# A change to a kernel

A Trainium2 kernel in raw Bass. Each change is traced through the code before it is run; then its result is given, and at the end why.

## The inputs

From the reference program:

~~~python
D_MODEL = 1024
BATCH = 1
SEQ = 512
DEPTH = 2
CHUNK = 64
N_MIXERS = 2
N_A = (DEPTH + 1) // 2
N_B = DEPTH // 2
D_RNN = D_MODEL
RG_BLOCKS = 4
RG_BW = D_RNN // RG_BLOCKS
CONV_W = 4
RG_C = 8.0
SB_HEADS = 16
SB_HEAD_DIM = D_MODEL // SB_HEADS
Q_BLOCK = 128
D_FF = int(math.ceil(8 * D_MODEL / 3 / 256) * 256)
RMS_EPS = 1e-6
DEPTH_2 = 1
GRID_W = 64
HEAD_DIM = 64
NA_HEADS = 8
NA_KH_MAX = 8
NA_KW = 16
NA_QBLK = 16
NA_BAND = 2 * NA_KW
NA_W = NA_HEADS * HEAD_DIM
GQA_HEADS = 8
GQA_KV_HEADS = 2
GQA_QBLK = 128
ROPE_THETA = 10000.0
GQA_Q_W = GQA_HEADS * HEAD_DIM
GQA_KV_W = GQA_KV_HEADS * HEAD_DIM
MEM_TOKENS = 256
MEM_HEADS = 4
MEM_HEAD_DIM = 128
MEM_W = MEM_HEADS * MEM_HEAD_DIM
N_BRANCH = 3
BRANCH_WIDTH = 512
GATE_W = N_BRANCH * D_MODEL
IN_W = 3 * NA_W + GQA_Q_W + 2 * GQA_KV_W + MEM_W + GATE_W
N_EXPERTS = 16
EC_CAPACITY_FACTOR = 2
D_FF_EXPERT = 1024
LN_EPS = 1e-5
DN_ALPHA = (2 * DEPTH_2) ** 0.25
DN_BETA = (8 * DEPTH_2) ** -0.25
NEG_INF = -1e30
def setup_inputs(seed=0):
    out = dict(first_inputs(seed))
    for name, value in second_inputs(seed + 1).items():
        if name != "x":
            out[name + "_2"] = value
    return out
def setup_inputs(seed=0):
    import zlib
    import numpy as np
    out = dict(_drawn_inputs(seed))
    spreads = {}
    factors = {'norm_mix_g': 2.92,
     'a_b_r': 8.0,
     'a_b_i': 8.0,
     'b_gate_2': 8.0,
     'na_rpb_2': 29.273,
     'gqa_q_gain_2': 8.0,
     'gqa_k_gain_2': 8.0,
     'ln2_b_2': 2.75}
    for name, (base, spread) in spreads.items():
        noise = np.random.default_rng([zlib.crc32(name.encode()), seed]).standard_normal(out[name].shape)
        drawn = base * np.exp(spread * noise) if base else spread * noise
        out[name] = __import__('jax').numpy.asarray(drawn.astype(out[name].dtype))
    for name, factor in factors.items():
        out[name] = (out[name] * factor).astype(out[name].dtype)
    return out
~~~

## The kernel

This version passes the check below. Parts that the changes do not touch are left out, as marked.

~~~python
import math
from collections import namedtuple
from contextlib import ExitStack
import numpy as np
import concourse.bass as bass
from concourse import mybir
F = mybir.dt.float32
R = mybir.dt.float32r
B16 = mybir.dt.bfloat16
ALU = mybir.AluOpType
ACT = mybir.ActivationFunctionType
AX = mybir.AxisListType
T = 512
D = 1024
DC = 8
# ... lines 16 to 20 left out
NRAW = 6
NSPL = 3
AHEAD = 2
NE = 16
CAP = 64
NEARLY = 10
NRING = 15
ONCE = (10, 11, 17, 18)
# ... lines 29 to 34 stand in the diff
               ("lam", 8), ("bg", 24), ("qg", 1), ("kg", 1), ("l1g", 8), ("l1b", 8), ("l2g", 8),
               ("l2b", 8), ("eps", 2)):
    VEC[_n] = _at
    _at += _w
NVEC = _at
CST = {}
_at = 0
for _n, _w in (("ident", 128), ("ones", 128), ("bones", 128), ("anti", 128), ("tri", 128), ("nmask", 128),
# ... lines 43 to 50 left out
class Signal:
    def __init__(self, sem, known, step=1):
        self.sem, self.known, self.step, self.n, self.at = sem, known, step, 0, {}
    def did(self, *event):
        self.n += self.step
        self.at[event] = self.n
        return self.sem, self.step
    def also(self, *event):
        self.at[event] = self.n
# ... lines 60 to 63 left out
class Order:
    def __init__(self):
        self.steps, self.units, self.groups = [], [], {}
        self.bank, self.before = {}, {}
        self.free, self.freed = list(range(8)), {}
    def add(self, *step):
        self.steps.append(step)
    def claim(self, *key):
        b = self.free.pop(0)
        self.bank[key], self.before[key] = b, self.freed.get(b)
    def release(self, key, signal, *event):
        b = self.bank[key]
        assert b not in self.free
        self.freed[b] = (signal, event)
        self.free.append(b)
    def only(self, *which):
        self.free = list(which)
    def unit(self, name, idx, tiles):
        self.units.append((name, idx, tiles))
        return len(self.units) - 1
    def group(self, key, units, rhs, fresh=False, n=T, k0=0):
# ... lines 85 to 96 left out
    def lin(self, key, units, rhs, fresh=False, n=T, k0=0):
        self.group(key, units, rhs, fresh, n, k0)
        self.tiles(key, 0, self.groups[key].total)
    def lin_steps(self, key, units, rhs, done, fresh=False, n=T, size=4):
        self.group(key, units, rhs, fresh, n)
        total = self.groups[key].total
        for k in range(0, total, size):
            self.tiles(key, k, min(k + size, total))
            if k + size >= total:
                done()
            yield
    def last(self, key):
        return "g", *key
def step(gen, n=1):
    for _ in range(n):
        if gen is not None:
            next(gen, None)
# ... lines 114 to 256 left out
def rest(o, n):
    o.claim("rs", n)
    o.add("rest", n)
    o.release(("rs", n), "root", "rs", n)
# ... lines 261 to 263 left out
def ffn_order(o, layer, norm):
    for half in range(2):
        for f in range(FH):
            i = half * FH + f
            o.lin(("g", layer, i), [("wg", (layer, i), 8)], "h", fresh=i == 0)
            if i == 0:
                rest(o, norm - 1)
            o.lin(("u", layer, i), [("wu", (layer, i), 8)], "h")
            o.add("swiglu", layer, half, f)
            o.release(("g", layer, i), "scaled", "g", layer, i)
            o.release(("u", layer, i), "scaled", "u", layer, i)
        for c in range(DC):
            key = ("d", layer, half, c)
            o.lin(key, [("wd", (layer, half, c, slice(None), slice(0, 6)), 6),
                        ("wd", (layer, half, c, slice(None), slice(6, 11)), 5)], ("m", layer, half), fresh=c == 0)
            add_x(o, key, c)
            if half == 1:
                o.add("high", norm, c)
                o.add("low", norm, c)
# ... lines 283 to 298 stand in the diff
            def done(c=c):
                add_x(o, ("out", 1, c), c)
# ... lines 301 to 338 stand in the diff
        o.freed[b] = ("soft", ("t", DC - 1, b // 3))
    o.only(0, 1, 2, 3, 4, 5, 6, 7)
    for c in range(DC):
        key = ("out", 1, c)
        if c % 4 == 0:
            u = o.unit("wbo", (slice(c, c + 3, 2), slice(None), DC - 1), 2)
        if c % 2:
            o.lin(key, [("wbo", (c,), 8)], "o")
        else:
            key = ("out", 1, c, "last")
            o.lin(key, [Part(u, c % 4 // 2, 1, c % 4 == 2)], "o", fresh=c == 0, k0=DC - 1)
# ... lines 350 to 352 left out
def mixer2_order(o):
    o.claim("mask")
    o.claim("mask2")
# ... lines 356 to 367 left out
        o.bank[key], o.before[key] = b, obank[b]
    def release_out(key, signal, *event):
        obank[o.bank[key]] = (signal, event)
    def natural(key):
        o.claim(*key)
        o.add("natural", key)
        o.release(key, "turned", *key)
    def gate(g, d, size=4):
        def done():
# ... lines 377 to 380 left out
    def branch(g, d, size=4):
        def done():
# ... lines 383 to 387 left out
    def branches(g, size=4):
        for d in range(DC):
            yield from branch(g, d, size)
    def mem_query(h):
        def done():
# ... lines 393 to 401 left out
    def staged(groups, work, counts, lag=2, then=None, defer=False):
# ... lines 403 to 454 left out
    def rope(name, tile, size=4):
        def done():
# ... lines 457 to 478 left out
    def values_gq():
        def done():
# ... lines 481 to 530 left out
    def na_pair(c):
        def project():
            for i, name in enumerate(("nq", "nk", "nv")):
                def done(name=name):
# ... lines 535 to 593 left out
        o.freed[b] = obank[b]
# ... lines 595 to 599 left out
    for tb in range(4):
# ... lines 601 to 610 left out
def experts_order(o, us):
# ... lines 612 to 622 left out
    def turned(tb):
        def run():
            for h in range(2):
                o.claim("xt", tb, h)
            o.add("x_turn", tb)
            o.release(("xt", tb, 0), "xnat", tb)
            o.release(("xt", tb, 1), "route", "xt", tb)
        return run
    def logits(tb, a=0, b=DC):
# ... lines 632 to 674 left out
        for tb in tbs:
# ... lines 676 to 751 left out
        for tb in tbs:
# ... lines 753 to 761 left out
    for tb in range(3):
# ... lines 763 to 787 left out
    for tb in range(4):
# ... lines 789 to 807 left out
def program(nc, I, OUT, plan, stop=None):
    o = whole_order()
    S = {}
    with ExitStack() as ctx:
        def sb(name, shape, dt=F, cx=None):
            return (cx or ctx).enter_context(nc.sbuf_tensor(name, shape, dt))
        def signal(name, step=1):
            S[name] = Signal(ctx.enter_context(nc.semaphore("s_" + name)), plan[name] if plan is not None else None, step)
# ... lines 816 to 820 left out
        LC = sb("LC", [128, 16])
# ... lines 822 to 824 left out
        SM = sb("SM", [128, 16])
# ... lines 826 to 830 left out
        SA = sb("SA", [128, T], F, dense)
        HH = sb("HH", [128, DC, T], R, dense)
        HL = sb("HL", [128, DC, T], R, dense)
        RAW = [sb(f"RAW{i}", [128, 1024], F, dense) for i in range(NRAW)]
        WH = [sb(f"WH{i}", [128, 1024], R, dense) for i in range(NSPL)]
        WL = [sb(f"WL{i}", [128, 1024], R, dense) for i in range(NSPL)]
        GX = sb("GX", [128, 2, T], F, dense)
        ph = ExitStack()
# ... lines 839 to 845 left out
        XCH = [sb(f"XCH{i}", [128, T], R, ph) for i in range(4)]
        XCL = [sb(f"XCL{i}", [128, T], R, ph) for i in range(4)]
        GG = [sb(f"GG{i}", [128, T], F, ph) for i in range(2)]
        RI = [sb(f"RI{i}", [128, 2, T], F, ph) for i in range(2)]
# ... lines 850 to 853 left out
        TA = [sb(f"TA{i}", [128, 3, T], F, ph) for i in range(2)]
        ph.close()
        MH, ML, G1, S1, U1 = [None] * 2, [None] * 2, [None] * 2, [None] * 2, [None] * 2
        for l in range(2):
            ph = ExitStack()
            MH[l] = sb(f"MH{l}", [128, FH, T], R, ph)
            ML[l] = sb(f"ML{l}", [128, FH, T], R, ph)
            G1[l] = sb(f"G1{l}", [128, 2, T], F, ph)
            S1[l] = sb(f"S1{l}", [128, 2, T], F, ph)
            U1[l] = sb(f"U1{l}", [128, 2, T], F, ph)
            ph.close()
# ... lines 865 to 872 stand in the diff
        ph.close()
        ph = ExitStack()
        YP = [sb(f"YP{i}", [128, 2, 4, T], R, ph) for i in range(2)]
        ACC = sb("ACC", [128, DC, T], F, ph)
        HB = sb("HB", [128, 24], F, ph)
# ... lines 878 to 894 left out
        NV, BI = [None] * 2, [None] * 2
# ... lines 896 to 906 left out
        GH = sb("GH", [128, DC, T], R, ph)
        GL = sb("GL", [128, DC, T], R, ph)
# ... lines 909 to 947 left out
        SL = early + late + once + x_slots
# ... lines 949 to 951 left out
        SD = sb("SD", [128, 3, 4], F, px)
# ... lines 953 to 961 left out
        lin, red, att, tr, ex = (signal(n) for n in ("lin", "red", "att", "tr", "ex"))
        whs, hi, sq, root, gate, soft, prob, turn, silu, yout, xnat, lnx = (signal(n) for n in (
            "whs", "hi", "sq", "root", "gate", "soft", "prob", "turn", "silu", "yout", "xnat", "lnx"))
        wlo, summed, lo, rsv, scaled, conv, xup, turned, stick, smax, masked, gated, roped, route, xs, mul, ln = (
            signal(n) for n in ("wlo", "summed", "lo", "rsv", "scaled", "conv", "xup", "turned", "stick", "smax",
                                "masked", "gated", "roped", "route", "xs", "mul", "ln"))
        sa, pool, acc, xnl, back = (signal(n) for n in ("sa", "pool", "acc", "xnl", "back"))
        def vec(n, i=0):
# ... lines 970 to 975 stand in the diff
        MML = YP[1][:, 1, :, :].rearrange("p a (b n) -> p (a b) n", n=256)
        NQ = [AT[:, 2 - 2 * i:4 - 2 * i, :] for i in range(2)]
        KG, VG = AT[:, 0, :], AT[:, 1, :]
        ZG = [AT[:, 2, :], AT[:, 3, :]]
        FLOOR = PO[:, 0:8]
        RQ = {f"q{c}": AF[:, 8 * (c % 2):8 * (c % 2) + 8] for c in range(4)}
        ROPE = {"k": KG, "q0": ZG[0], "q1": ZG[1], "q2": ZG[0], "q3": ZG[1]}
        NT = [t[:, :].rearrange("p (j n) -> p j n", n=128) for t in (ST, SA)]
# ... lines 984 to 986 left out
        def bank(*key):
            return PS[:, o.bank[key], :]
# ... lines 989 to 996 left out
        def freed(*key):
            name, event = o.before[key]
            return S[name](*event)
# ... lines 1000 to 1015 left out
        def sp_program(e):
            e.dma_start(V[:, :], I["vec"]).then_inc(*d_vec.did())
            for u, (name, idx, nt) in enumerate(units):
                if u == 2:
                    e.wait_ge(*d_x[2]())
# ... lines 1021 to 1032 stand in the diff
                j = slot(i)
                if i == 0:
                    e.wait_ge(*lin(*o.last(("br", 0, DC - 1))))
                elif i == 7:
                    e.wait_ge(*lo("g", DC - 1))
                elif i == NEARLY - 1:
                    e.wait_ge(*gated("upto"))
                elif i == NEARLY:
                    e.wait_ge(*lin("mix", 3, 1))
# ... lines 1042 to 1048 left out
                else:
                    dst = SL[j][:, :].rearrange("p (e f n) -> p e f n", e=2, f=2)
                    e.dma_start(dst[:, 0], src[0]).then_inc(*d_slot[j].did(i, "first"))
                    e.dma_start(dst[:, 1], src[1]).then_inc(*d_slot[j].did(i))
# ... lines 1053 to 1058 left out
        def pool_program(e):
            e.memset(WM[:, :].bitcast(F), 1.0).then_inc(*pool.did("warm"))
            e.memset(ON[:, :], 1.0).then_inc(*pool.did("ones"))
            for i in range(2):
                e.memset(XB[i][:, 0:4], 0.0).then_inc(*pool.did("pad", i))
            for kind, *a in o.steps:
# ... lines 1065 to 1081 left out
                elif kind == "na_bias":
# ... lines 1083 to 1089 left out
                    for p in range(2):
                        for r in range(8):
                            src = bass.AP(I["rpb"].tensor, (2 * c + p) * 465 + 31 * r, [[1, 16], [31, 8], [1, 48]])
                            dst = BI[c % 2][16 * r:16 * r + 16, p, :].rearrange("i (a w) -> i a w", a=8)
                            e.dma_start(dst, src).then_inc(*d_bias[c % 2].did(c, p, r))
                elif kind == "na_mask":
                    c, cb = a
                    f = BAND[cb] - 16 * cb + 16
                    if c:
                        e.wait_ge(*tr("nt", c - 1, cb))
# ... lines 1100 to 1148 left out
        def act_program(e):
            for c in range(DC):
                e.dma_start(X[:, c, :], I["x"][:, c, :]).then_inc(*d_x[c].did())
            for kind, *a in o.steps:
# ... lines 1153 to 1156 left out
                elif kind == "high":
# ... lines 1158 to 1163 left out
                    if n:
                        if c >= 2:
                            e.wait_ge(*sa(n, c - 2))
                        e.activation(SQ[:, c % 2, :], X[:, c, :], ACT.Square).then_inc(*sq.did(n, c))
                elif kind == "squares":
# ... lines 1169 to 1172 left out
                    e.activation(SM[:, 0:1], vec("eps", 0), ACT.Sqrt).then_inc(*gate.did("lam", 3))
                elif kind == "rest":
                    n, = a
                    e.wait_ge(*red("rs", n))
                    e.activation(ST[:, :], bank("rs", n), ACT.Sqrt, bias=vec("eps", 0), scale=1.0 / D).then_inc(
                        *root.did("rs", n))
                elif kind == "taps":
                    c, = a
                    p, s = c % 2, c % 4
                    e.wait_ge(*scaled("x", c))
                    if c >= 4:
                        e.wait_ge(*pool("ix", c // 2 - 2, p))
                    e.activation(XC[s][:, :], XB[p][:, 4:T + 4], ACT.Identity, bias=vec("cb", c),
                                 scale=vec("cw", 24 + c)).then_inc(*gate.did("tap", c))
                elif kind == "x_high":
# ... lines 1188 to 1190 left out
                    if n >= 2:
                        e.wait_ge(*lin("ri", n - 2, 1, 1))
                    e.activation(XCH[s][:, :], XC[s][:, :], ACT.Copy).then_inc(*hi.did("xc", c))
                elif kind == "lam" and a[0] == 0:
# ... lines 1195 to 1197 left out
                    e.activation(LC[:, 8:16], LC[:, 8:16], ACT.Exp, scale=-1.0).then_inc(*gate.did("lam", 1))
                    e.wait_ge(*gate("lam", 1))
                    e.activation(LC[:, 8:16], LC[:, 8:16], ACT.Ln, bias=1.0).then_inc(*gate.did("lam", 2))
                elif kind == "sigmoid":
                    n, p, w = a
                    e.wait_ge(*lin("ri", n, p, w))
                    if n:
                        e.wait_ge(*pool("u", n - 1, p))
                    e.activation(RI[p][:, w, :], bank("ri", n, p, w), ACT.Sigmoid,
                                 bias=vec(("br", "bi")[w], 2 * n + p)).then_inc(*gate.did("ri", n, p, w))
                elif kind == "decay":
                    n, = a
                    for p in range(2):
                        c = 2 * n + p
                        if n:
                            e.wait_ge(*lo("y", c - 2))
# ... lines 1214 to 1216 left out
                        e.activation(TA[p][:, 0, :], RI[p][:, 0, :], ACT.Exp, scale=LC[:, c:c + 1]).then_inc(
                            *gate.did("a", n, p))
                        e.activation(TA[p][:, 1, :], RI[p][:, 0, :], ACT.Tanh, scale=LC[:, 8 + c:9 + c]).then_inc(
# ... lines 1220 to 1222 left out
                elif kind == "decay_root":
                    n, = a
                    for p in range(2):
                        e.wait_ge(*conv("max", n, p))
                        e.activation(TA[p][:, 2, :], TA[p][:, 2, :], ACT.Sqrt).then_inc(*gate.did("mult", n, p))
                elif kind == "gelu":
                    n, = a
                    for p in range(2):
                        e.wait_ge(*scaled("gt", 2 * n + p))
                        e.activation(GG[p][:, :], GG[p][:, :], ACT.Gelu_apprx_tanh).then_inc(*gate.did("gelu", n, p))
                elif kind == "scan_out":
                    n, = a
                    for p in range(2):
                        e.wait_ge(*conv("y", n, p))
                        e.activation(YH[:, 2 * n + p, :], TA[p][:, 1, :], ACT.Copy).then_inc(*hi.did("y", 2 * n + p))
                elif kind == "swiglu":
                    l, half, f = a
                    z, i = f % 2, half * FH + f
                    e.wait_ge(*scaled("g", l, i))
# ... lines 1242 to 1247 stand in the diff
                    for p in range(2):
                        e.activation(ZP[p][:, :], heads_bank(p)[:, 0:1280], ACT.Softplus).then_inc(*soft.did("p", c, p))
                elif kind == "weigh":
                    c, p = a
                    e.wait_ge(*stick("e", c, p))
                    e.activation(ZP[p][:, :], ZP[p][:, :], ACT.Exp).then_inc(*soft.did("w", c, p))
                elif kind == "turn_w":
                    c, p = a
                    e.wait_ge(*tr("w", c, p))
                    e.activation(WT[p][:, :], heads_bank(p)[:, 0:1280], ACT.Copy).then_inc(*soft.did("t", c, p))
                elif kind == "heads":
                    c, = a
                    e.wait_ge(*att("val", c))
                    e.activation(OH[:, c, :], bank("val", c), ACT.Copy).then_inc(*hi.did("o", c))
                elif kind == "mem_halves":
                    e.wait_ge(*d_mem())
                    for c in range(DC):
                        e.activation(MMH[:, c, :], MF[:, c, :], ACT.Copy).then_inc(*hi.did("mem", c))
                elif kind == "gate2":
                    g, d = a
                    G = ACC[:, d, :] if g == 2 else GX[:, d % 2, :]
                    e.wait_ge(*scaled("gate", g, d))
                    e.activation(G, G, ACT.Tanh, bias=HB[:, 8 * g + d:8 * g + d + 1], scale=0.5).then_inc(*gate.did("g", g, d))
# ... lines 1271 to 1279 left out
                elif kind == "mem_values":
                    h, = a
                    e.wait_ge(*att("mo", h))
                    e.activation(YP[0][:, 0, h, :], bank("mo", h), ACT.Copy).then_inc(*hi.did("b", 8 + h))
                elif kind == "rope_a":
                    name, = a
                    e.wait_ge(*scaled("rope", name))
                    e.activation(SQ[:, 0, :], ROPE[name], ACT.Square).then_inc(*sq.did("rope", name))
                elif kind == "rope_b":
                    name, = a
                    e.wait_ge(*red("rope", name))
                    e.activation(ST[:, :], bank("rope_n", name), ACT.Sqrt, bias=vec("eps", 0), scale=1.0 / 64).then_inc(
                        *root.did("rope", name))
                elif kind == "query":
                    name, = a
                    e.wait_ge(*lin(*o.last(("rope", name))))
                    if name in ("q2", "q3"):
                        e.wait_ge(*att("gs", int(name[1]) - 2, 3))
                    elif name == "q1":
                        e.wait_ge(*tr("vgn"))
                    e.activation(ROPE[name], bank("rope", name), ACT.Copy, scale=vec("qg")).then_inc(*root.did("raw", name))
                    e.activation(SQ[:, 0, :], bank("rope", name), ACT.Square).then_inc(*sq.did("rope", name))
                elif kind == "query_norm":
                    name, = a
                    e.wait_ge(*roped("sum", name))
                    e.activation(RQ[name], RQ[name], ACT.Sqrt).then_inc(*root.did("rope", name))
                elif kind == "gqa_score":
# ... lines 1307 to 1309 left out
                    for y in range(2):
                        if 4 * c + u >= 2:
                            e.wait_ge(*tr("gt2", *divmod(4 * c + u - 2, 4), y))
                        e.activation(PG[2 * k + y][:, :], bank("gs", c, u, y), ACT.Exp, bias=SM[:, 8 * k + 2 + y:8 * k + 3 + y],
                                     scale=RQ[f"q{c}"][:, 2 * u + y:2 * u + y + 1], accum_out=SM[:, 8 * k + 4 + y:8 * k + 5 + y]).then_inc(
# ... lines 1315 to 1356 left out
                elif kind == "norm":
                    n, tb = a
                    e.wait_ge(*ln("shift", n, tb))
                    e.activation(XF[:, tb, 0:512], bank(("mix", "fin")[n], tb, 0), ACT.Identity,
                                 bias=SD[:, 2, tb:tb + 1], scale=SD[:, 1, tb:tb + 1]).then_inc(*lnx.did("x", n, tb))
                    if n and tb % 2 == 0:
                        e.activation(XF[:, tb, 512:1024], bank("fin", tb, 1), ACT.Identity, bias=SD[:, 2, tb:tb + 1],
                                     scale=SD[:, 1, tb:tb + 1]).then_inc(*lnx.did("x", 1, tb, 1))
# ... lines 1365 to 1403 left out
                elif kind == "back":
# ... lines 1405 to 1409 left out
                    e.activation(HG[:, 512 * (c % 2):512 * (c % 2) + 512], bank("xr", c), ACT.Identity,
                                 bias=LC[:, 8 + c:9 + c], scale=LC[:, c:c + 1]).then_inc(*back.did(c))
# ... lines 1412 to 1429 left out
        def dve_split(e, u):
            n = units[u][2] * 128
            wh, wl, raw = WH[u % NSPL][:, 0:n], WL[u % NSPL][:, 0:n], RAW[u % NRAW][:, 0:n]
# ... lines 1433 to 1437 left out
        def dve_scaled(e, dst, src, done, event, m=1.0, r=None):
# ... lines 1439 to 1458 left out
        def dve_program(e):
            for kind, *a in o.steps:
# ... lines 1461 to 1471 left out
                elif kind == "squares":
                    for c in range(1, DC):
# ... lines 1474 to 1476 left out
                        e.tensor_tensor(SA[:, :], SA[:, :] if c > 1 else S0[:, 0, :], S0[:, c, :], ALU.add).then_inc(
                            *summed.did(c))
                elif kind == "rest":
                    n, = a
                    e.wait_ge(*root("rs", n))
                    e.reciprocal(RS[:, :], ST[:, :]).then_inc(*rsv.did(n))
                    e.wait_ge(*rsv(n))
# ... lines 1484 to 1536 left out
                elif kind == "add_x":
                    key, c, m = a
                    e.wait_ge(*lin(*o.last(key)))
# ... lines 1540 to 1544 left out
                elif kind == "swiglu":
# ... lines 1546 to 1548 left out
                    dve_scaled(e, U1[l][:, z, :], bank("u", l, i), o.last(("u", l, i)), ("u", l, i))
                    e.wait_ge(*scaled("u", l, i))
                    e.wait_ge(*silu("f", l, i))
                    e.tensor_tensor(U1[l][:, z, :], U1[l][:, z, :], S1[l][:, z, :], ALU.mult).then_inc(*mul.did("f", l, i))
                    dve_low(e, ML[l][:, f, :], U1[l][:, z, :], MH[l][:, f, :], "m", l, half, f)
# ... lines 1554 to 1567 stand in the diff
                    for i in range(4):
                        back = ZP[p][:, OFF[3 - i]:OFF[3 - i] + WID[3 - i]][:, ::-1]
                        e.tensor_tensor_scan(back, ones[:, 0:1].to_broadcast([128, WID[3 - i]]), back, 0.0, ALU.mult,
                                             ALU.add).then_inc(*stick.did("s", c, p, i))
                elif kind == "weigh":
# ... lines 1573 to 1576 left out
                elif kind == "heads":
                    c, = a
                    dve_low(e, OL[:, c, :], bank("val", c), OH[:, c, :], "o", c)
                elif kind == "m2_consts":
                    for n, (a0, w) in enumerate(((0, 512), (512, 256))):
                        e.wait_ge(*red("mask", n))
                        e.tensor_copy(cst("mask", a0, w), bank(("mask", "mask2")[n])[:, 0:w]).then_inc(
                            *gated.did("mask", n, "copy"))
                        if n == 1:
                            e.tensor_copy(LB[:, :], bank("mask2")[:, 256:272]).then_inc(*gated.did("lb"))
                            e.tensor_tensor(WRT[:, :, :], WRT[:, :, :],
                                            V[:, VEC["l1g"]:VEC["l1g"] + DC].unsqueeze(2).to_broadcast([128, DC, NE]),
                                            ALU.mult).then_inc(*scaled.did("router"))
# ... lines 1590 to 1607 left out
                elif kind == "mk":
                    h, = a
                    e.wait_ge(*lin(*o.last(("mk", h))))
                    e.tensor_copy(MKV[:, h, 0, :], bank("mk", h)[:, 0:256]).then_inc(*scaled.did("mk", h))
                elif kind == "mv":
                    h, = a
                    e.wait_ge(*lin(*o.last(("mv", h))))
                    if h >= 2:
                        e.wait_ge(*tr("mvn", h - 2))
                    e.tensor_copy(VT[:, h % 2, :], bank("mv", h)[:, 0:256]).then_inc(*scaled.did("mv", h))
                elif kind == "natural":
                    key, = a
                    e.wait_ge(*tr(*key))
                    if key[0] == "mvn":
                        e.tensor_copy(MKV[:, key[1], 1, :], bank(*key)[:, 0:256]).then_inc(*turned.did(*key))
                    elif key[0] == "vgn":
                        e.tensor_copy(VG, bank(*key)).then_inc(*turned.did(*key))
                    else:
                        _, c, j = key
                        e.tensor_copy(NV[c % 2][:, 512 * j:512 * j + 512], bank(*key)).then_inc(*turned.did(*key))
                elif kind == "gate2":
                    g, d = a
                    G = ACC[:, d, :] if g == 2 else GX[:, d % 2, :]
# ... lines 1631 to 1635 left out
                elif kind == "branch":
                    g, d = a
                    G = ACC[:, d, :] if g == 2 else GX[:, d % 2, :]
                    e.wait_ge(*gate("g", g, d))
                    e.wait_ge(*lin(*o.last(("br", g, d))))
# ... lines 1641 to 1916 left out
        def pe_tiles(e, key, k0, k1):
            g, k = o.groups[key], 0
            out = bank(*key)[:, 0:g.n]
            for u, first, nt, ends in g.units:
                wh, wl = WH[u % NSPL], WL[u % NSPL]
                for t in range(nt):
                    if k0 <= k < k1:
# ... lines 1924 to 1927 left out
                        xh, xl = pe_operand(e, g, key, g.k0 + k)
# ... lines 1929 to 1939 left out
        def pe_operand(e, g, key, k):
            if g.rhs == "h":
                if g.fresh:
                    e.wait_ge(*lo("h", {"x": 0, "g": 1 + 2 * key[1], "qkv": 2, "qm": 4}[key[0]], k))
                return HH[:, k, :], HL[:, k, :]
            if g.rhs == "y":
                if g.fresh:
                    e.wait_ge(*lo("y", k))
                return YH[:, k, :], YL[:, k, :]
            if g.rhs == "o":
                if g.fresh:
                    e.wait_ge(*lo("o", k))
                return OH[:, k, :], OL[:, k, :]
            if g.rhs == "mem":
                if g.fresh:
                    e.wait_ge(*lo("mem", k))
                return MMH[:, k, :], MML[:, k, :]
            if g.rhs == "g":
                if g.fresh:
                    e.wait_ge(*lo("g", k))
                return GH[:, k, :], GL[:, k, :]
            kind, l, *half = g.rhs if len(g.rhs) > 2 else (*g.rhs, None)
            if kind == "m":
                if g.fresh:
                    e.wait_ge(*lo("m", l, half[0], k))
                return MH[l][:, k, :], ML[l][:, k, :]
            if g.fresh:
                e.wait_ge(*lo("b", 4 * l + k))
            return YP[l % 2][:, 0, k, :], YP[l % 2][:, 1, k, :]
        def pe_turn(e, key, parts):
            for j, src in enumerate(parts):
                m = e.transpose(bank(*key)[:, 128 * j:128 * j + 128], src, ident)
                if j == len(parts) - 1:
                    m.then_inc(*tr.did(*key))
        def pe_program(e):
            for kind, *a in o.steps:
                if kind == "mm":
                    pe_tiles(e, *a)
                elif kind == "warm0":
# ... lines 1979 to 1981 left out
                    m.then_inc(*red.did("warm0"))
                elif kind == "rest":
                    n, = a
                    if n == 0:
                        e.wait_ge(*pool("ones"))
# ... lines 1987 to 1990 left out
                    e.wait_ge(*(sa(n, 7) if n else summed(7)))
                    e.matmul(bank("rs", n), ones if n else ON[:, :], SA[:, :], start=True, stop=True).then_inc(
                        *red.did("rs", n))
                elif kind == "gates":
                    n, u = a
                    e.wait_ge(*wlo("u", u))
                    wh, wl = WH[u % NSPL], WL[u % NSPL]
                    for p in range(2):
                        for w in range(2):
# ... lines 2000 to 2002 left out
                            for k in range(2):
                                m, s = (w * 2 + p) * 2 + k, 2 * (n % 2) + k
                                if p + w == 0:
                                    e.wait_ge(*lo("xc", 2 * n + k))
                                ws = slice(128 * m, 128 * m + 128)
                                e.matmul(out, wh[:, ws], XCH[s][:, :], start=k == 0, stop=False)
                                e.matmul(out, wh[:, ws], XCL[s][:, :], start=False, stop=False)
                                i = e.matmul(out, wl[:, ws], XCH[s][:, :], start=False, stop=k == 1)
                            i.then_inc(*lin.did("ri", n, p, w))
                    lin.also("u", u)
                elif kind == "m2_consts":
                    for n, (a0, w) in enumerate(((0, 512), (512, 256))):
                        if o.before[(("mask",), ("mask2",))[n]]:
                            e.wait_ge(*freed(("mask", "mask2")[n]))
                        m = e.matmul(bank(("mask", "mask2")[n])[:, 0:w], anti, cst("mask", a0, w), start=True, stop=True)
                        if n == 1:
                            for c in range(DC):
# ... lines 2020 to 2031 stand in the diff
                    for b in before:
                        if b:
                            e.wait_ge(*S[b[0]](*b[1]))
                    if c == 0:
                        e.wait_ge(*stick("consts"))
                    else:
                        e.wait_ge(*soft("t", c - 1, 1))
                    e.wait_ge(*scaled("qkv", c, 1))
                    for i in (2, 0, 1, 3):
                        f, n = OFF[3 - i], WID[3 - i]
                        for p in range(2):
                            r = slice(64 * p, 64 * p + 64)
                            e.matmul(heads_bank(p)[:, f:f + n], QK[z][r, 0, 128 * i:128 * i + 128], QK[z][r, 1, 0:n],
                                     start=i != 0, stop=False, skip_group_check=True)
                    for i in (2, 0, 1, 3):
                        f = OFF[3 - i] + 128 * i
                        for p in range(2):
                            m = e.matmul(heads_bank(p)[:, f:f + 128], IB[:, 128:256], IB[:, 0:128], start=False,
                                         stop=True, skip_group_check=True)
                    m.then_inc(*att.did("sc", c))
                elif kind == "turn_w":
                    c, p = a
                    e.wait_ge(*soft("w", c, p))
                    for i in range(4):
                        for j in range(i + 1):
                            f, t = OFF[3 - i] + 128 * j, OFF[j] + 128 * (i - j)
                            m = e.transpose(heads_bank(p)[:, t:t + 128], ZP[p][:, f:f + 128], ident)
                    m.then_inc(*tr.did("w", c, p))
                elif kind == "values":
# ... lines 2061 to 2071 stand in the diff
                    key, = a
                    e.wait_ge(*freed(*key))
                    if key[0] == "mvn":
                        h = key[1]
                        e.wait_ge(*scaled("mv", h))
                        pe_turn(e, key, [VT[:, h % 2, 0:128], VT[:, h % 2, 128:256]])
                    elif key[0] == "vgn":
                        e.wait_ge(*scaled("vg"))
                        pe_turn(e, key, [ZG[1][:, 128 * j:128 * j + 128] for j in range(4)])
                    else:
                        _, c, j = key
                        e.wait_ge(*scaled("nv", c))
                        pe_turn(e, key, [NB[:, cb, 128 * hf:128 * hf + 128] for cb in (2 * j, 2 * j + 1) for hf in range(2)])
                elif kind == "mem_score":
                    h, u, k = a
                    e.wait_ge(*freed("ms", h, u))
                    e.wait_ge(*scaled("qm", h))
                    e.wait_ge(*scaled("mk", h))
# ... lines 2090 to 2096 left out
                elif kind == "mem_values":
# ... lines 2098 to 2100 left out
                    e.wait_ge(*turned("mvn", h))
# ... lines 2102 to 2111 left out
                elif kind == "floor":
# ... lines 2113 to 2116 left out
                    m.then_inc(*red.did("floor"))
                elif kind == "query_norm":
# ... lines 2119 to 2124 left out
                    m.then_inc(*red.did("rope", name))
                elif kind == "rope_c":
                    name, = a
                    e.wait_ge(*freed("rope_s", name))
                    e.wait_ge(*(roped("n", name) if name == "k" else root("raw", name)))
# ... lines 2130 to 2197 left out
                elif kind == "mix":
                    k, u, tbs = a
                    wh, wl = WH[u % NSPL], WL[u % NSPL]
# ... lines 2201 to 2203 left out
                    for tb in tbs:
                        xh, xl = (G[:, k, 128 * tb:128 * tb + 128] for G in (GH, GL))
# ... lines 2206 to 2264 left out
                elif kind == "places":
# ... lines 2266 to 2271 left out
                    for j in range(1, 4):
                        e.matmul(pos[:, :, 16 * j:64], UT[:, 128:256], ch[:, :, 0:64 - 16 * j], start=False, stop=False,
                                 skip_group_check=True)
# ... lines 2275 to 2449 left out
def _layout(a):
    f = {k: np.asarray(v) for k, v in a.items()}
    col = lambda v: np.ascontiguousarray(v.reshape(-1, 128).T)
    vec = np.zeros((128, NVEC), np.float32)
# ... lines 2454 to 2492 left out
        "wout": _tiles(f["a_w_out"][0]),
# ... lines 2494 to 2496 left out
        "wqkv": _tiles(f["b_w_qkv"][0]),
# ... lines 2498 to 2522 left out
~~~

## The check

Each version is built for the chip and then run in the instruction-level simulator with its race detector on. The run must end, and the outputs must be finite and agree with the reference within bounds. A version can fail by a data race, a semaphore race, a deadlock, NaN or inf, wrong values, a read of memory that it has not written, or a refusal by the build. The simulator fills memory that was never written with NaN and refuses most reads of bytes that still belong to an earlier tile. The race detector takes semaphore waits and drains, with what follows from them, as order. Queue order serves between TensorE's matmuls and transposes, except in the row-tile case below; on another engine it does not order a compute instruction's write after an earlier compute instruction's read, whatever the distance. It also counts as data races, when nothing orders them, two engines on one PSUM bank and 32-partition quadrant, reads included; two matmuls from different row tiles of one tiling mode into one bank and quadrant; and two Pool instructions in which different Q7 cores both read or both write the same 16 partitions, the cores being counted from each operand's start partition. A wait on an engine's compute instruction covers its earlier compute instructions. Most reads of SBUF or PSUM bytes last written under another tensor's name are refused, padding included.

## Change 1, to the kernel above

~~~diff
--- before.py
+++ after.py
@@ -29,6 +29,7 @@
 NBACK = 4
 NGATE = 4
 NWARM = 21
+NNAT = 8
 VEC = {}
 _at = 0
 for _n, _w in (("gmix", 16), ("gffn", 16), ("gfin", 8), ("cw", 32), ("cb", 8), ("br", 8), ("bi", 8),
@@ -283,16 +284,12 @@
 def sb_order(o):
     def project():
         for c in range(DC):
-            for i in range(3):
+            for i in range(2):
                 def done(c=c, i=i):
-                    if c == 0 and i == 0:
-                        rest(o, 2)
                     o.add("qkv", c, i)
                     o.release(("qkv", c, i), "scaled", "qkv", c, i)
-                work = o.lin_steps(("qkv", c, i), [("wqkv", (8 * i + c,), 8)], "h", done, fresh=c + i == 0, size=2)
+                work = o.lin_steps(("qkv", c, i), [("wqkv", (8 * i + c,), 8)], "h", done, size=2)
                 step(work)
-                if c and i == 0:
-                    natural(c - 1)
                 yield
                 yield from work
         for c in range(0, DC, 2):
@@ -301,38 +298,49 @@
             work = o.lin_steps(("out", 1, c), [("wbo", (c, slice(None), slice(0, DC - 1)), DC - 1)], "o", done,
                                fresh=c == 0, size=2)
             step(work)
-            if c == 0:
-                natural(DC - 1)
             yield
             yield from work
-    def natural(c):
-        o.claim("vn", c)
-        o.add("vn", c)
-        o.release(("vn", c), "turned", "vn", c)
+    def by_token(g):
+        for tb in range(4):
+            o.claim("vt", g, tb)
+        for j in range(4):
+            u = o.unit("wqkv", (slice(16 + 4 * g, 20 + 4 * g), slice(None), slice(2 * j, 2 * j + 2)), 8)
+            o.add("split", u + AHEAD)
+            o.add("vt", g, j, u)
+        if g == 0:
+            o.claim("rst")
+            o.add("rest_t")
+            o.release(("rst",), "root", "rest_t")
+            rest(o, 2)
+        for tb in range(4):
+            o.add("vt_out", g, tb)
+            o.release(("vt", g, tb), ("lo", "hi")[tb % 2], "vt", g, tb)
     def values(c):
         o.claim("val", c)
         o.add("values", c)
         o.add("heads", c)
         o.release(("val", c), "lo", "o", c)
     o.add("sb_consts")
+    for g in range(NNAT // 4):
+        by_token(g)
     at = [o.freed.get(b) for b in range(6)]
     o.only(6, 7)
     fill = project()
-    step(fill, 13)
+    step(fill, 9)
     for c in range(DC):
         o.add("scores", c, at if c == 0 else [])
         o.add("stick", c, 0)
         if c:
             values(c - 1)
         o.add("weigh", c, 0)
-        step(fill, 3)
+        step(fill, 2)
         o.add("stick", c, 1)
         o.add("weigh", c, 1)
         step(fill, 2)
         o.add("turn_w", c, 0)
         step(fill, 2)
         o.add("turn_w", c, 1)
-        step(fill, 5)
+        step(fill, 6 if c == DC - 1 else 2)
     values(DC - 1)
     finish(fill)
     for b in range(6):
@@ -865,8 +873,8 @@
         ph = ExitStack()
         OH = sb("OH", [128, DC, T], R, ph)
         OL = sb("OL", [128, DC, T], R, ph)
-        QK = [sb(f"QK{i}", [128, 3, T], F, ph) for i in range(2)]
-        VN = [sb(f"VN{i}", [128, T], F, ph) for i in range(2)]
+        QK = [sb(f"QK{i}", [128, 2, T], F, ph) for i in range(2)]
+        VA = sb("VA", [128, NNAT // 4, 4, 512], F, ph)
         ZP = [sb(f"ZP{i}", [128, 1280], F, ph) for i in range(2)]
         WT = [sb(f"WT{i}", [128, 1280], F, ph) for i in range(2)]
         IB = sb("IB", [128, 256], B16, ph)
@@ -970,6 +978,7 @@
             return V[:, VEC[n] + i:VEC[n] + i + 1]
         def cst(n, a=0, w=128):
             return C[:, CST[n] + a:CST[n] + a + w]
+        RT = SM[:, 0:4]
         ident, ones, bones, anti = cst("ident"), cst("ones"), cst("bones"), cst("anti")
         MF = AT[:, :, :].rearrange("p a (b n) -> p (a b) n", n=256)
         MMH = YP[1][:, 0, :, :].rearrange("p a (b n) -> p (a b) n", n=256)
@@ -1021,12 +1030,13 @@
                 if u >= NRAW:
                     e.wait_ge(*wlo("u", u - NRAW))
                 src = I[name][idx]
+                by_k = name == "wqkv" and len(idx) == 3
                 if name in ("wbo", "w2o") and len(idx) == 3 and isinstance(idx[2], int):
                     src = src.rearrange("c p n -> p c n")
-                elif name == "wout" and isinstance(idx[0], slice):
+                elif by_k or name == "wout" and isinstance(idx[0], slice):
                     src = src.rearrange("c p a n -> p c a n")
                 dst = RAW[u % NRAW][:, 0:nt * 128]
-                dst = (dst.rearrange("p (c a b) -> p c a b", c=4, a=2) if name == "wout" and isinstance(idx[0], slice)
+                dst = (dst.rearrange("p (c a b) -> p c a b", c=4, a=2) if by_k or name == "wout" and isinstance(idx[0], slice)
                        else dst.rearrange("p (a b) -> p a b", a=nt))
                 e.dma_start(dst, src).then_inc(*d_raw[u % NRAW].did(u))
             for i, src in enumerate(loads):
@@ -1242,6 +1252,16 @@
                     e.activation(S1[l][:, z, :], G1[l][:, z, :], ACT.Silu).then_inc(*silu.did("f", l, i))
                     e.wait_ge(*mul("f", l, i))
                     e.activation(MH[l][:, f, :], U1[l][:, z, :], ACT.Copy).then_inc(*hi.did("m", l, half, f))
+                elif kind == "rest_t":
+                    e.wait_ge(*red("rest_t"))
+                    e.activation(RT, bank("rst")[:, 0:4], ACT.Sqrt, bias=vec("eps", 0), scale=1.0 / D).then_inc(
+                        *root.did("rest_t"))
+                elif kind == "vt_out" and a[1] % 2:
+                    g, tb = a
+                    e.wait_ge(*lin("vt", g, tb))
+                    e.wait_ge(*rsv("rest_t"))
+                    e.activation(VA[:, g, tb, :], bank("vt", g, tb), ACT.Copy, scale=RT[:, tb:tb + 1]).then_inc(
+                        *hi.did("vt", g, tb))
                 elif kind == "scores":
                     c, _ = a
                     e.wait_ge(*att("sc", c))
@@ -1554,14 +1574,19 @@
                 elif kind == "sb_consts":
                     e.tensor_copy(IB[:, 0:128], ident).then_inc(*stick.did("ident"))
                     e.tensor_copy(IB[:, 128:256], cst("nmask")).then_inc(*stick.did("consts"))
+                elif kind == "rest_t":
+                    e.wait_ge(*root("rest_t"))
+                    e.reciprocal(RT, RT).then_inc(*rsv.did("rest_t"))
+                    e.wait_ge(*rsv("rest_t"))
+                elif kind == "vt_out" and a[1] % 2 == 0:
+                    g, tb = a
+                    e.wait_ge(*lin("vt", g, tb))
+                    e.tensor_scalar(VA[:, g, tb, :], bank("vt", g, tb), RT[:, tb:tb + 1], None, ALU.mult).then_inc(
+                        *lo.did("vt", g, tb))
                 elif kind == "qkv":
                     c, i = a
                     dve_scaled(e, QK[c % 2][:, i, :], bank("qkv", c, i), o.last(("qkv", c, i)), ("qkv", c, i),
                                0.125 if i == 0 else 1.0)
-                elif kind == "vn":
-                    c, = a
-                    e.wait_ge(*tr("vn", c))
-                    e.tensor_copy(VN[c % 2][:, :], bank("vn", c)).then_inc(*turned.did("vn", c))
                 elif kind == "stick":
                     c, p = a
                     e.wait_ge(*soft("p", c, p))
@@ -2020,12 +2045,34 @@
                                 m = e.matmul(bank("mask2")[:, 256:272], vec("l1b", c).to_broadcast([128, 128]),
                                              WRT[:, c, :], start=c == 0, stop=c == DC - 1, skip_group_check=True)
                         m.then_inc(*red.did("mask", n))
-                elif kind == "vn":
-                    c, = a
-                    z = c % 2
-                    e.wait_ge(*freed("vn", c))
-                    e.wait_ge(*scaled("qkv", c, 2))
-                    pe_turn(e, ("vn", c), [QK[z][:, 2, 128 * j:128 * j + 128] for j in range(4)])
+                elif kind == "vt":
+                    g, j, u = a
+                    e.wait_ge(*wlo("u", u))
+                    for k in (2 * j, 2 * j + 1):
+                        wh, wl = (W[u % NSPL][:, :].rearrange("p (c a b) -> p a c b", c=4, a=2)[:, k % 2] for W in (WH, WL))
+                        if g == 0:
+                            e.wait_ge(*lo("h", 2, k))
+                        for tb in range(4):
+                            if k == 0 and o.before["vt", g, tb]:
+                                e.wait_ge(*freed("vt", g, tb))
+                            xh, xl = (H[:, k, 128 * tb:128 * tb + 128] for H in (HH, HL))
+                            e.matmul(bank("vt", g, tb), xh, wh, start=k == 0, stop=False)
+                            e.matmul(bank("vt", g, tb), xh, wl, start=False, stop=False)
+                            m = e.matmul(bank("vt", g, tb), xl, wh, start=False, stop=k == DC - 1)
+                            if k == DC - 1:
+                                m.then_inc(*lin.did("vt", g, tb))
+                    if j < 3:
+                        m.then_inc(*lin.did("u", u))
+                    else:
+                        lin.also("u", u)
+                elif kind == "rest_t":
+                    if o.before["rst",]:
+                        e.wait_ge(*freed("rst"))
+                    e.wait_ge(*sa(2, 7))
+                    for tb in range(4):
+                        m = e.matmul(bank("rst")[:, tb:tb + 1], SA[:, 128 * tb:128 * tb + 128], ones[:, 0:1], start=True,
+                                     stop=True, skip_group_check=True)
+                    m.then_inc(*red.did("rest_t"))
                 elif kind == "scores":
                     c, before = a
                     z = c % 2
@@ -2061,11 +2108,13 @@
                     c, = a
                     e.wait_ge(*freed("val", c))
                     e.wait_ge(*soft("t", c, 1))
-                    e.wait_ge(*turned("vn", c))
+                    if c % 4 == 0:
+                        e.wait_ge(*lo("vt", c // 4, 2))
+                        e.wait_ge(*hi("vt", c // 4, 3))
                     for j in range(4):
                         for p in range(2):
-                            r = 128 * j + 64 * p
-                            m = e.matmul(bank("val", c)[64 * p:64 * p + 64, 128 * j:512], VN[c % 2][:, r:r + 64],
+                            r = 128 * (c % 4) + 64 * p
+                            m = e.matmul(bank("val", c)[64 * p:64 * p + 64, 128 * j:512], VA[:, c // 4, j, r:r + 64],
                                          WT[p][:, OFF[j]:OFF[j] + WID[j]], start=j == 0, stop=j == 3, skip_group_check=True)
                     m.then_inc(*att.did("val", c))
                 elif kind == "natural":
~~~

### Trace

1. Hunks in order.
   - `NNAT = 8` is a new constant.
   - `project` loops `range(2)` and drops `fresh` and the inner `rest`. Both `natural` hooks and the `vn` steps go.
   - `by_token` claims four banks `vt` per g, plus bank `rst`, and adds four eight-tile units per g.
   - The `fill` counts change.
   - QK shrinks from 3 to 2 planes. VN (4 KiB) becomes VA, `[128, 2, 4, 512]` F (16 KiB).
   - `RT = SM[:, 0:4]`.
   - The SP load gains `by_k`.
   - ACT gains `rest_t` and odd `vt_out`. DVE gains `rest_t` and even `vt_out`, and loses `vn`.
   - PE gains `vt` and `rest_t`, loses `vn`. `values` reads VA under new waits.

2. Weights load. `I["wqkv"][(8*i+c,)]` is one column tile of eight k-tiles. The new idx for g=0, j=0 is `(slice(16, 20), slice(None), slice(0, 2))`, giving [4, 128, 2, 128]. It is rearranged to p c a n and meets `dst` "p (c a b)" with c=4, a=2, b=128. Tiles 16..23 are V, since i=2 used 8*2+c. g=1, j=3 takes columns 20..23 and k 6, 7, all in range. Old entries have `len(idx) == 1`, so they keep their path. Shapes agree on both sides.

3. Ring of split weights. Does every `("u", u)` get one event? For j<3, `m` is the tb=3, odd-k matmul and `lin.did("u", u)` attaches to it. There k is at most 5, so the inner `then_inc` never fires on that instruction. For j=3, k=7 fires `lin.did("vt", g, tb)` for tb 0..3, then `lin.also("u", u)` takes the tb=3 count. Split u+2 precedes use of u, and units are created in consumption order, because `project` starts only after `by_token`. PE waits `wlo("u", u)` before reading. The slot waits in `dve_split` are left out.

4. Arithmetic of `vt`. `xh` is HH[:, k, 128 tokens] as stationary; `wh` is [128, 4, 128] at k%2, moving 512 columns. The output is [128 tokens, 512], one full bank. The sum is xh·wh + xh·wl + xl·wh, with start only on k=0's first matmul and stop on k=7's last. Four groups interleave, but in four separate banks, so no `start` clears another's bits. The moving operand is three-dimensional against a two-dimensional output; the element counts are equal at 512. Both operands are R, as in `gates`.

5. Is the removed `fresh` missed? It waited `lo("h", 2, k)` for k 0..7. `vt` with g=0 waits the same event for each k on PE, ahead of every qkv matmul on that queue. The wait has moved, not vanished.

6. Token scale. SA[:, 128tb..] as lhsT against `ones[:, 0:1]` gives one per-token sum in column tb. Each column uses `start=True` in one bank; the PSUM page says such a start clears bits, not data, and nothing accumulates afterwards. PE waits `sa(2, 7)`. ACT waits `red("rest_t")`, writes RT; DVE waits `root("rest_t")`, inverts in place, waits its own `rsv("rest_t")`, and ACT's odd copies wait it too. So the same-engine read of a fresh scalar, which the Trainium skill's VectorE page warns about, is fenced. The scale is 1/D with eps, as in `rest`. V formerly used m = 1.0, so no 0.125 is due.

7. Could SA be overwritten under the `rest_t` matmuls? The next norm's squares come from ACT's `sq(3, c)`, issued after ACT waited `red("rest_t")`. PE has finished those reads by then, whichever engine adds into SA.

8. Banks. Say g=0 claims b0..b3, `rst` b4, `rs` b5, releasing 4, 5, 0..3. g=1 takes b6, b7, b4, b5. PE waits `freed("vt", g, tb)` at k=0; b4's event is `root("rest_t")`, after ACT's read, and b5's is `root("rs", 2)`. The `rst` claim also waits its predecessor. `vt_out` releases by "lo" for tb 0, 2 (DVE) and "hi" for 1, 3 (ACT), matching who reads. `at` is taken afterwards, so `scores` 0 waits for the last readers of banks 0..5, and qkv claims 6 and 7 carry their own `before`.

9. Fill counts. Eight tiles at size 2 give 4 yields per i: 8 per c, formerly 12. The first call advances 9, finishing c=0 and starting c=1. Each c then takes 2+2+2+2 = 8, so before `scores` c there are 9+8c ≥ 8c+8: QK is complete. At c=4 that is 41, needing 40. At c=7 it is 65 of 64, so step 65 started out 0 with k=0, 1. c=7 takes 2+2+2+6 = 12, as the old 3+2+2+5 did. Out's k=6 tile is step 68, after `values(6)` and its `heads`. Within two banks, one open group plus one `val` always fits.

10. QK reuse. qkv(c+1) overwrites the plane read by scores c-1. DVE has executed `stick` c, waiting `soft("p", c, 0)`, which follows `att("sc", c)`. So PE's reads are done; no dropped `vn` wait carried this. What `dve_scaled` itself waits is left out.

11. VA's bytes. In the phase, OH and OL take 32 KiB, QK 8, so VA is 40..56 KiB. Under it, MH/ML end at 44 KiB (FH is 11), then G1 44..48, S1 48..52, U1 52..56. Are their readers finished before DVE or ACT writes VA? ML is read by PE before `vt`, and both writers wait `lin("vt", g, tb)`. The U1, S1 and G1 readers lead to `lo("m", ...)`, which PE waited before the down matmuls. Ordered for both writers. ZP, WT and IB shift by 8 KiB to end near 76.5 KiB; the full total cannot be formed, nor the lines that place later tensors.

12. `values`. c=0 reads VA[:, 0, j, 64p..], c=5 reads VA[:, 1, j, 128+64p..], c=7 ends at 512. These equal the former transposed columns. Waits at c=0 and c=4 are `lo("vt", g, 2)` and `hi("vt", g, 3)`; each covers that engine's earlier copy (tb 0, tb 1). c=1..3 follow on the PE queue. All bytes are written under VA's own name. An ACT `Copy` with a pointer scale already appears in `query`, and `tensor_scalar` reads one PSUM input, which is legal.

13. RT shares SM with an earlier ACT write, `SM[:, 0:1]`, and with later GQA columns. The earlier write precedes many ACT-to-PE-to-ACT waits; the later ones follow a whole ffn.

14. Weighing. No fault emerges. The riskiest new access is the write of VA over FFN 0's ML, G1, S1 and U1, closed by `e.wait_ge(*lin("vt", g, tb))`. Remaining doubt lies in unseen lines: later tensors' placement, SBUF total, and any stale event reference. The forecast is a pass.

Verdict before the run: it passes the check (chance of passing: 82 in 100).

### Result

The version passed the check.

## Why change 1 passed

A near version deadlocked:

~~~text
DeadlockException: Deadlock detected!
simulate(): machine quiescent with 32 timeline(s) still parked — deadlock:
  core 0 I-10098: parked on SemWait { wait: SyncWait { sync_type: semaphore, id: 159, ant_name: Some("s_lo"), wait_mode: sem_ge_imm, wait_value: Some(73), wait_reg: None }, receive_overhead_ns: 29 }
  core 0 I-1133: parked on SemWait { wait: SyncWait { sync_type: semaphore, id: 147, ant_name: Some("s_sq"), wait_mode: sem_ge_imm, wait_value: Some(25), wait_reg: None }, receive_overhead_ns: 35 }
[cut]
~~~

From that version to this one:

~~~diff
--- before.py
+++ after.py
@@ -341,5 +341,5 @@
         step(fill, 2)
         o.add("turn_w", c, 1)
-        step(fill, 3)
+        step(fill, 6 if c == DC - 1 else 2)
     values(DC - 1)
     finish(fill)
~~~

The fragile place is the fill schedule. `project` yields 64 times for q and k, four per key. Step 65 then starts `("out", 1, 0)`, whose chunks are k = 0–1, 2–3, 4–5 and 6, so k = 6 is step 68. With `fresh=c == 0`, PE meets `e.wait_ge(*lo("o", k))` for each k. `lo("o", 6)` is raised only after `values(6)`, a PE step emitted in pass c = 7.

The passing version has taken 9 + 8·7 = 65 steps before `scores` 7. `values(6)` is emitted before the first fill of that pass, and step 68 comes in the second.

With `step(fill, 3)` each pass took 9, so 63 steps preceded pass 6. Its first three fills ran 64–65, 66–67 and 68–69. Step 68 therefore stood between `turn_w` (6, 0) and `turn_w` (6, 1), ahead of the `values(6)` it needed. PE would wait for work queued behind itself. `step(fill, 6 if c == DC - 1 else 2)` prevents that.

The message shows `s_lo` parked at 73. That this is `lo("o", 6)` is likely, since only this line differs; the `s_sq` wait at 25 is likely downstream. The deciding rule comes from the code: PE executes `o.steps` in emission order.

On a chip. No chip run of this version is shown, and a pass in the simulator leaves that open.

The trace in hindsight. The forecast was right. Step 9 decided it: 8 steps per pass, 65 before `scores` 7, and the k = 6 tile at step 68 after `values(6)`. Those counts recompute. It did not name the deadlock that one more step per pass causes, and step 14 ranked the VA overlay as the riskiest access instead. Step 3 left the slot waits of `dve_split` open, step 10 the waits of `dve_scaled`, and step 8 assumed a bank order with "Say". The pass settles, for the simulator, the doubts of step 14 about placement, SBUF space and stale event references.

To carry over. When interleaved filler work changes length, recount at which step each filler chunk is emitted, and check that any work on that same queue which an in-order wait in it needs, directly or through other engines, is emitted earlier.
